# A change to a kernel

A Trainium2 kernel in raw Bass for eight cores. Each change is traced through the code before it is run; then its result is given, and at the end why.

## The inputs

From the reference program:

~~~python
D_MODEL = 1024
BATCH = 8
SEQ = 2048
DEPTH = 2
CHUNK = 64
N_MIXERS = 2
N_ATTN_LAYERS = (DEPTH + 1) // 2
N_LRU_LAYERS = DEPTH // 2
N_HEADS = 16
HEAD_DIM = D_MODEL // N_HEADS
LEFT_CHUNKS = 8
BAND_CHUNKS = LEFT_CHUNKS + 1
MAX_REL_DIST = 128
LRU_WIDTH = D_MODEL
LRU_BLOCKS = 16
LRU_BLOCK_W = LRU_WIDTH // LRU_BLOCKS
LRU_C = 8.0
CONV_WIDTH = 4
D_FF = 2816
NORM_EPS = 1e-6
MASK_VALUE = -1e30
kernel_name = "hybrid_chunked_attn_rglru_macaron"
def setup_inputs(seed: int = 0) -> dict:
    key = jax.random.key(seed)
    ks = jax.random.split(key, 24)
    na, nl = N_ATTN_LAYERS, N_LRU_LAYERS
    u = jax.random.uniform(ks[20], (nl, LRU_WIDTH), jnp.float32, minval=0.9, maxval=0.999)
    s_lam = u ** (1.0 / LRU_C)
    lam = jnp.log(s_lam) - jnp.log1p(-s_lam)
    return {
        "x": _normal(ks[0], (BATCH, SEQ, D_MODEL), 1.0),
        "norm_ffn_pre": 1.0 + _normal(ks[1], (DEPTH, D_MODEL), 0.1),
        "ffn_pre_w_in": _normal(ks[2], (DEPTH, D_MODEL, 2 * D_FF), D_MODEL ** -0.5),
        "ffn_pre_w_out": _normal(ks[3], (DEPTH, D_FF, D_MODEL), D_FF ** -0.5),
        "norm_mix": 1.0 + _normal(ks[4], (DEPTH, D_MODEL), 0.1),
        "norm_ffn_post": 1.0 + _normal(ks[5], (DEPTH, D_MODEL), 0.1),
        "ffn_post_w_in": _normal(ks[6], (DEPTH, D_MODEL, 2 * D_FF), D_MODEL ** -0.5),
        "ffn_post_w_out": _normal(ks[7], (DEPTH, D_FF, D_MODEL), D_FF ** -0.5),
        "attn_w_in": _normal(ks[8], (na, D_MODEL, 3 * D_MODEL), D_MODEL ** -0.5),
        "attn_q_gain": 1.0 + _normal(ks[9], (na, HEAD_DIM), 0.1),
        "attn_k_gain": 1.0 + _normal(ks[10], (na, HEAD_DIM), 0.1),
        "attn_rel_bias": _normal(ks[11], (na, N_HEADS, 2 * MAX_REL_DIST + 1), 0.5),
        "attn_w_out": _normal(ks[12], (na, D_MODEL, D_MODEL), D_MODEL ** -0.5),
        "lru_w_in": _normal(ks[13], (nl, D_MODEL, 2 * LRU_WIDTH), D_MODEL ** -0.5),
        "lru_conv_w": _normal(ks[14], (nl, CONV_WIDTH, LRU_WIDTH), CONV_WIDTH ** -0.5),
        "lru_conv_b": _normal(ks[15], (nl, LRU_WIDTH), 0.02),
        "lru_w_a": _normal(ks[16], (nl, LRU_BLOCKS, LRU_BLOCK_W, LRU_BLOCK_W), LRU_BLOCK_W ** -0.5),
        "lru_b_a": _normal(ks[17], (nl, LRU_WIDTH), 0.1),
        "lru_w_x": _normal(ks[18], (nl, LRU_BLOCKS, LRU_BLOCK_W, LRU_BLOCK_W), LRU_BLOCK_W ** -0.5),
        "lru_b_x": _normal(ks[19], (nl, LRU_WIDTH), 0.1),
        "lru_lambda": lam,
        "lru_w_out": _normal(ks[21], (nl, LRU_WIDTH, D_MODEL), LRU_WIDTH ** -0.5),
    }
~~~

## The kernel

This version passes the check below. Parts that the changes do not touch are left out, as marked.

~~~python
import contextlib
import numpy as np
import concourse.bass as bass
import concourse.mybir as mybir
from concourse.bass_utils import run_bass_kernel_spmd
F32 = mybir.dt.float32
BF16 = mybir.dt.bfloat16
AF = mybir.ActivationFunctionType
ALU = mybir.AluOpType
D = 1024
SEQ = 2048
NB = 8
NCH = 8
NT = 4
TT = 512
DFF = 2816
NF = 22
EPS = 1e-6
NHEAD = 16
NSLOT = 10
TAILJ = 20
ENGS = ("pe", "act", "dve", "pool", "sp")
PLAN = [
# ... lines 24 to 38 left out
LRU_X = {
# ... lines 40 to 47 left out
    def __init__(self, name=""):
        self.name = name
        self.last_w = None
        self.readers = []
class Op:
    __slots__ = ("eng", "fn", "idx", "deps", "needs_inc", "inc_val", "is_dma", "dma_sem_id", "dma_val")
    def __init__(self, eng, fn, is_dma=False):
        self.eng = eng
        self.fn = fn
        self.idx = -1
        self.deps = []
        self.needs_inc = False
        self.inc_val = 0
        self.is_dma = is_dma
        self.dma_sem_id = None
        self.dma_val = 0
class Prog:
    def __init__(self):
        self.ops = {e: [] for e in ENGS}
        self.pending = {e: [] for e in ENGS}
        self.dma_counts = []
    def new_dma_sem(self):
        self.dma_counts.append(0)
        return len(self.dma_counts) - 1
# ... lines 72 to 96 left out
    def op(self, eng, fn, reads=(), writes=(), extra=()):
        self.pending[eng].extend(extra)
        return self._add(Op(eng, fn), list(reads), list(writes))
    def dma(self, eng, fn, sem_id, reads=(), writes=(), extra=()):
        op = Op(eng, fn, is_dma=True)
        op.dma_sem_id = sem_id
        self.dma_counts[sem_id] += 16
        op.dma_val = self.dma_counts[sem_id]
        self.pending[eng].extend(extra)
        return self._add(op, list(reads), list(writes))
    def barrier(self, engs=("pe", "act", "dve")):
        lasts = [self.ops[e][-1] for e in engs if self.ops[e]]
        for e in engs:
            self.pending[e].extend(lasts)
    def emit(self, nc, final_wait_ops=()):
# ... lines 112 to 123 left out
        with contextlib.ExitStack() as st:
            esem = {e: st.enter_context(nc.semaphore("s_" + e)) for e in ENGS}
            dsem = [st.enter_context(nc.semaphore("d_%d" % i)) for i in range(nd)]
            block = st.enter_context(nc.Block())
            def run(e, eng):
                waited_e = {x: 0 for x in ENGS}
                waited_d = [0] * nd
                for op in self.ops[e]:
                    waits = []
                    for d in op.deps:
# ... lines 134 to 137 left out
                        else:
                            if d.eng == e and e == "pe":
                                continue
                            if waited_e[d.eng] < d.inc_val:
                                waits.append((esem[d.eng], d.inc_val))
                                waited_e[d.eng] = d.inc_val
                    best = {}
                    for sem, val in waits:
                        k = id(sem)
                        if k not in best or best[k][1] < val:
                            best[k] = (sem, val)
                    waits = list(best.values())
                    embed = None
                    if waits and not op.is_dma:
                        embed = waits.pop()
                    for sem, val in waits:
                        eng.wait_ge(sem, val)
                    ins = op.fn(eng)
                    if embed is not None:
                        ins._wait_ge(embed[0], embed[1])
                    if op.is_dma:
                        ins.then_inc(dsem[op.dma_sem_id], 16)
                    elif op.needs_inc:
                        ins.then_inc(esem[e], 1)
                if e == "sp":
# ... lines 163 to 167 left out
            def _(eng):
                run("sp", eng)
            @block.tensor
            def _(eng):
                run("pe", eng)
            @block.scalar
            def _(eng):
                run("act", eng)
            @block.vector
            def _(eng):
                run("dve", eng)
            @block.gpsimd
            def _(eng):
                run("pool", eng)
CV_GAIN = 0
CV_QG = 48
CV_KG = 49
CV_CW = 50
CV_CB = 82
CV_BA = 90
CV_BX = 98
CV_LAM = 106
CV_C = 114
NCV = 130
DC_NEGC = 64
NDC = 80
class Builder:
    def __init__(self, n_sub=6):
# ... lines 196 to 199 left out
        dt = nc.dram_tensor
        self.xT_d = dt("xT", [D, SEQ], F32, kind="ExternalInput").ap()
        self.cvec_d = dt("cvec", [128, NCV], F32, kind="ExternalInput").ap()
        self.fwin_d = dt("ffn_win", [4, NF, 128, 2048], F32, kind="ExternalInput").ap()
        self.fwout_d = dt("ffn_wout", [4, DFF, D], F32, kind="ExternalInput").ap()
        self.awin_d = dt("attn_win", [8, 128, 3072], F32, kind="ExternalInput").ap()
        self.awout_d = dt("attn_wout", [D, D], F32, kind="ExternalInput").ap()
        self.bias_d = dt("bias_tab", [8, 128, 512], F32, kind="ExternalInput").ap()
        self.lwin_d = dt("lru_win", [8, 128, 2048], F32, kind="ExternalInput").ap()
        self.lbd_d = dt("lru_bd", [128, 2048], F32, kind="ExternalInput").ap()
        self.lwout_d = dt("lru_wout", [D, D], F32, kind="ExternalInput").ap()
        self.out_d = dt("outT", [D, SEQ], F32, kind="ExternalOutput").ap()
        total = nc.sbuf_bytes_remaining
        nbytes = (total // 64) * 64 - 64
        self.arena_t = nc.alloc_sbuf_tensor("arena", [128, nbytes // 2], BF16)
        self.arena_bytes = nbytes
        self.off = 0
        self.pall = nc.alloc_psum_tensor("ps", [128, 8 * 512], F32)
        self.psum = [self.pall[:, i * 512:(i + 1) * 512] for i in range(8)]
        self.ps_t = [T("ps%d" % i) for i in range(8)]
        self.xT = self.alloc([128, NCH, SEQ], F32)
        self.x_t = [[T() for _ in range(NT)] for _ in range(NCH)]
        self.hT = self.alloc([128, NCH, SEQ], BF16)
        self.h_t = [[T() for _ in range(NT)] for _ in range(NCH)]
        self.cv = self.alloc([128, NCV], F32)
        self.cv_t = T("cv")
        self.dc = self.alloc([128, NDC], F32)
        self.dc_t = T("dc")
        self.ones = self.alloc([128, 128], BF16)
        self.bones = self.alloc([128, 128], BF16)
        self.const_t = T("consts")
        self.rs2 = self.alloc([128, 2 * TT], F32)
        self.rs = [self.rs2[:, 0:TT], self.rs2[:, TT:2 * TT]]
        self.rs_t = [T(), T()]
        self.NSQ = 2
        self.sq = [self.alloc([128, TT], BF16) for _ in range(self.NSQ)]
        self.sq_t = [T() for _ in range(self.NSQ)]
        self.sq_cnt = 0
        self.rs_cnt = 0
        self.WAflat = self.alloc([128, 3 * 3072], BF16)
        self.WA = [self.WAflat[:, i * 3072:(i + 1) * 3072] for i in range(3)]
        self.WA_t = [T() for _ in range(3)]
        self.WA_sem = [self.P.new_dma_sem() for _ in range(3)]
        self.NWB = NSLOT
        self.WBflat = self.alloc([128, self.NWB * 1024], BF16)
        self.WBall = self.WBflat.rearrange("p (a b) -> p a b", a=self.NWB)
        self.WB_t = [T() for _ in range(self.NWB)]
        self.WB_sem = [self.P.new_dma_sem() for _ in range(self.NWB)]
        self.bias_sem = self.P.new_dma_sem()
        self.norm_done = set()
        self.slots = self.alloc([128, NSLOT, SEQ], BF16)
        self.slot_t = [[T() for _ in range(NT)] for _ in range(NSLOT)]
        self.arena_base = self.off
        self.off = self.arena_base + 24576
        self.sg = [self.alloc([128, TT], BF16) for _ in range(2)]
        self.sg_t = [T(), T()]
        self.sem_c = self.P.new_dma_sem()
        self.sem_x = [self.P.new_dma_sem() for _ in range(NCH)]
        self.sem_x0 = [self.P.new_dma_sem() for _ in range(NCH)]
        self.x_last = []
        self.sem_o = self.P.new_dma_sem()
        self.sem_misc = self.P.new_dma_sem()
        self.wa_cnt = 0
        self.wb_extra = []
        self.out_ops = []
    def alloc(self, shape, dtype):
        esz = 4 if dtype == F32 else 2
        n = 1
        for s in shape[1:]:
            n *= s
        nb = n * esz
        off = self.off
        self.off = (off + nb + 63) // 64 * 64
        assert self.off <= self.arena_bytes, ("SBUF overflow", self.off, self.arena_bytes)
        v = self.arena_t[:, off // 2: off // 2 + nb // 2]
        if dtype == F32:
            v = v.bitcast(F32)
        if len(shape) == 3:
            v = v.rearrange("p (a b) -> p a b", a=shape[1])
        elif len(shape) == 4:
            v = v.rearrange("p (a b c) -> p a b c", a=shape[1], b=shape[2])
        return v
    def start_next(self):
        self.need = next(self.nxt) if self.nxt is not None else None
    def pull(self, tmax, cnt=99):
        while cnt > 0 and self.need is not None and self.need <= tmax:
            self.need = next(self.nxt, None)
            cnt -= 1
    def mm(self, bank, out_ap, lhsT, rhs, start, stop, reads):
        self.P.op("pe", lambda e: e.matmul(out_ap, lhsT, rhs, start=start, stop=stop),
                  reads=reads, writes=[self.ps_t[bank]])
    def act(self, out, in_, func, reads, writes, scale=None, bias=None):
        kw = {}
        if scale is not None:
            kw["scale"] = scale
        if bias is not None:
            kw["bias"] = bias
        self.P.op("act", lambda e: e.activation(out=out, in_=in_, func=func, **kw), reads=reads, writes=writes)
    def stt(self, out, in0, scalar, in1, op0, op1, reads, writes):
        self.P.op("dve", lambda e: e.scalar_tensor_tensor(out=out, in0=in0, scalar=scalar, in1=in1, op0=op0, op1=op1),
                  reads=reads, writes=writes)
    def tt(self, out, in0, in1, op, reads, writes, eng="dve"):
        self.P.op(eng, lambda e: e.tensor_tensor(out=out, in0=in0, in1=in1, op=op), reads=reads, writes=writes)
    def ts(self, out, in0, s1, s2, op0, op1, reads, writes, eng="dve"):
        if op1 is None:
            self.P.op(eng, lambda e: e.tensor_scalar(out=out, in0=in0, scalar1=s1, scalar2=None, op0=op0),
                      reads=reads, writes=writes)
        else:
            self.P.op(eng, lambda e: e.tensor_scalar(out=out, in0=in0, scalar1=s1, scalar2=s2, op0=op0, op1=op1),
                      reads=reads, writes=writes)
    def cvcol(self, c, n=1):
        return self.cv[:, c:c + n]
    def dccol(self, c, n=1):
        return self.dc[:, c:c + n]
    def init(self):
        P = self.P
        P.dma("sp", lambda e: e.dma_start(out=self.cv, in_=self.cvec_d), self.sem_c, writes=[self.cv_t])
        for t in range(NT):
            grp = []
            for c in range(NCH):
                grp.append(P.dma("sp", lambda e, c=c, t=t: e.dma_start(out=self.xT[:, c, t * TT:(t + 1) * TT],
                                                                        in_=self.xT_d[c * 128:(c + 1) * 128, t * TT:(t + 1) * TT]),
                                 self.sem_x0[c] if t == 0 else self.sem_x[t], writes=[self.x_t[c][t]]))
            self.x_last.append(grp[-1])
            if t > 0:
                for op in grp:
                    op.dma_val = grp[-1].dma_val
        ct = [self.const_t]
        P.op("dve", lambda e: e.memset(self.ones, 1.0), writes=ct)
        P.op("dve", lambda e: e.memset(self.bones, 0.0), writes=ct)
        P.op("dve", lambda e: e.memset(self.bones[0:64, 0:64], 1.0), writes=ct)
        P.op("dve", lambda e: e.memset(self.bones[64:128, 64:128], 1.0), writes=ct)
        rd = [self.cv_t, self.dc_t]
        wr = [self.dc_t]
        lam = self.cvcol(CV_LAM, 8)
        s0 = self.dc[:, 40:48]
        s1 = self.dc[:, 48:56]
        s2 = self.dc[:, 56:64]
        cl = self.dc[:, 8:16]
        self.ts(self.dc[:, 0:1], self.cvcol(CV_KG), 8.0, None, ALU.mult, None, rd, wr)
        self.ts(self.dc[:, DC_NEGC:DC_NEGC + 16], self.cvcol(CV_C, 16), -1.0, None, ALU.mult, None, rd, wr)
        self.ts(s1, lam, -1.0, None, ALU.mult, None, rd, wr)
        self.tt(s0, s1, lam, ALU.max, rd, wr)
        self.act(s0, s0, AF.Exp, rd, wr, scale=-1.0)
        self.ts(s1, s0, 1.0, None, ALU.add, None, rd, wr)
        self.act(s2, s1, AF.Ln, rd, wr)
        self.ts(s1, s1, -1.0, 1e-30, ALU.add, ALU.max, rd, wr)
        P.op("dve", lambda e: e.reciprocal(out=s1, in_=s1), reads=rd, writes=wr)
        self.tt(s2, s2, s0, ALU.mult, rd, wr)
        self.tt(s2, s2, s1, ALU.mult, rd, wr)
        self.ts(s0, lam, -1.0, 0.0, ALU.mult, ALU.max, rd, wr)
        self.tt(s2, s2, s0, ALU.add, rd, wr)
        self.ts(cl, s2, -8.0, None, ALU.mult, None, rd, wr)
        self.ts(self.dc[:, 16:24], cl, 0.5, None, ALU.mult, None, rd, wr)
        self.ts(self.dc[:, 24:32], self.cvcol(CV_BA, 8), 0.5, None, ALU.mult, None, rd, wr)
        self.ts(self.dc[:, 32:40], self.cvcol(CV_BX, 8), 0.5, None, ALU.mult, None, rd, wr)
    def nS(self, n, t, c):
        k = self.sq_cnt % self.NSQ
        self.sq_cnt += 1
        self.sq_of[c] = k
        self.act(self.sq[k], self.xT[:, c, t * TT:(t + 1) * TT], AF.Square, [self.x_t[c][t]], [self.sq_t[k]])
    def nM(self, c, sb=6):
        k = self.sq_of[c]
        self.mm(sb, self.psum[sb], self.ones, self.sq[k], c == 0, c == NCH - 1, [self.sq_t[k], self.const_t])
    def nF(self, sb=6, rb=7):
        r = self.rs_cnt % 2
        self.rs_cnt += 1
        self.act(self.rs[r], self.psum[sb], AF.Ln, [self.ps_t[sb]], [self.rs_t[r]], scale=1.0 / D, bias=EPS)
        self.act(self.psum[rb], self.rs[r], AF.Exp, [self.rs_t[r]], [self.ps_t[rb]], scale=-0.5)
    def nA(self, n, t, c, rb=7):
        tsl = slice(t * TT, (t + 1) * TT)
        self.stt(self.hT[:, c, tsl], self.xT[:, c, tsl], self.cvcol(CV_GAIN + n * 8 + c), self.psum[rb],
                 ALU.mult, ALU.mult, [self.x_t[c][t], self.ps_t[rb], self.cv_t], [self.h_t[c][t]])
    def norm_ops(self, n, t, sb=6, rb=7):
        def sm(c):
            self.nS(n, t, c)
            self.nM(c, sb)
        ops = [lambda c=c: sm(c) for c in range(NCH)]
        ops.append(lambda: self.nF(sb, rb))
        ops += [lambda c=c: self.nA(n, t, c, rb) for c in range(NCH)]
        return ops
    def last_tile(self, n, chunk, micro, sb=6, rb=7):
        t = NT - 1
        per = (len(micro) + 6) // 7 if micro else 0
        todo, out = [], []
        def roll(k):
            while todo and k > 0:
                if len(out) == 2:
                    self.nM(out.pop(0), sb)
                self.nS(n, t, todo[0])
                out.append(todo.pop(0))
                k -= 1
        for c in range(NCH):
            chunk(c)
            if n is None:
                continue
            for _ in range(per):
                if micro:
                    micro.pop(0)()
            todo.append(c)
            if len(micro) <= NCH + 1:
                roll(2)
        if n is None:
            return
        while micro:
            micro.pop(0)()
        roll(NCH)
        self.pull(-1)
        self.pull(2, 1)
        while out:
            self.nM(out.pop(0), sb)
        self.nF(sb, rb)
        for c in range(4):
            self.nA(n, t, c, rb)
        self.pull(2, 2)
        for c in range(4, 8):
            self.nA(n, t, c, rb)
        self.pull(2)
    def ffn(self, fi, n):
        P = self.P
        sg, sg_t = self.sg, self.sg_t
        wa_slot = {}
        def load_win(j, extra=()):
            s = self.wa_cnt % 3
            self.wa_cnt += 1
            wa_slot[j] = s
            P.dma("pool", lambda e: e.dma_start(out=self.WA[s][:, 0:2048], in_=self.fwin_d[fi, j], max_dma_last_dim=4096),
                  self.WA_sem[s], writes=[self.WA_t[s]], extra=extra)
        def load_wout(rows, ex=()):
            for j in rows:
                s = j % NSLOT
                P.dma("pool", lambda e, s=s, j=j: e.dma_start(out=self.WBall[:, s, :], in_=self.fwout_d[fi, j * 128:(j + 1) * 128, :],
                                                                max_dma_last_dim=4096),
                      self.WB_sem[s], writes=[self.WB_t[s]], extra=list(self.wb_extra) + list(ex))
        first_phase = (fi == 0)
        if first_phase:
            for j in range(3):
                load_win(j, extra=[self.x_last[j - 1]] if j > 0 else ())
        else:
            load_win(0)
            yield -1
            load_win(1)
        cnt = [0, 0]
        ub = {}
        def U_(j, t):
            s = wa_slot[j]
            w = self.WA[s][:, 0:2048].rearrange("p (k m) -> p k m", k=8)
            b = cnt[0] % 2
            cnt[0] += 1
            ub[(j, t)] = b
            tsl = slice(t * TT, (t + 1) * TT)
            for kc in range(NCH):
                self.mm(b, self.psum[b], w[:, kc, 0:128], self.hT[:, kc, tsl], kc == 0, kc == NCH - 1,
                        [self.WA_t[s], self.h_t[kc][t]])
        def G_(j, t):
            s = wa_slot[j]
            w = self.WA[s][:, 0:2048].rearrange("p (k m) -> p k m", k=8)
            b = ub[(j, t)]
            tsl = slice(t * TT, (t + 1) * TT)
            for kc in range(NCH):
                self.mm(2 + b, self.psum[2 + b], w[:, kc, 128:256], self.hT[:, kc, tsl], kc == 0, kc == NCH - 1,
                        [self.WA_t[s], self.h_t[kc][t]])
            self.act(sg[b], self.psum[b], AF.Silu, [self.ps_t[b]], [sg_t[b]])
            self.tt(self.slots[:, j % NSLOT, tsl], sg[b], self.psum[2 + b], ALU.mult,
                    [sg_t[b], self.ps_t[2 + b]], [self.slot_t[j % NSLOT][t]])
        def UG(j, tiles=range(NT)):
            for t in tiles:
                U_(j, t)
                G_(j, t)
            if j + 3 < NF and NT - 1 in tiles:
                load_win(j + 3)
        def OUT(rows, t, c):
            tsl = slice(t * TT, (t + 1) * TT)
            b = 4 + cnt[1] % 2
            cnt[1] += 1
            for j in rows:
                s = j % NSLOT
                self.mm(b, self.psum[b], self.WBall[:, s, c * 128:(c + 1) * 128], self.slots[:, s, tsl],
                        j == rows[0], j == rows[-1], [self.WB_t[s], self.slot_t[s][t]])
            self.stt(self.xT[:, c, tsl], self.psum[b], 0.5, self.xT[:, c, tsl], ALU.mult, ALU.add,
                     [self.ps_t[b], self.x_t[c][t]], [self.x_t[c][t]])
        if not first_phase:
            for t in range(NT):
                yield t
                if t == 0:
                    load_win(2)
                U_(0, t)
                yield t
                G_(0, t)
            load_win(3)
            load_wout((0, 1))
        if first_phase:
            sqw = [[self.WBflat[:, (8 * u + c) * TT:(8 * u + c + 1) * TT] for c in range(NCH)] for u in range(2)]
            sqw_t = [[T() for _ in range(NCH)] for _ in range(2)]
            def squares(t):
                for c in range(NCH):
                    self.act(sqw[t % 2][c], self.xT[:, c, t * TT:(t + 1) * TT], AF.Square, [self.x_t[c][t]], [sqw_t[t % 2][c]])
            def sums(t):
                for c in range(NCH):
                    self.mm(6, self.psum[6], self.ones, sqw[t % 2][c], c == 0, c == NCH - 1, [sqw_t[t % 2][c], self.const_t])
                self.nF()
                for c in range(NCH):
                    self.nA(n, t, c)
            def U(j, t):
                UG(j, (t,))
            squares(0)
            sums(0)
            squares(1)
            U(0, 0)
            U(1, 0)
            sums(1)
            squares(2)
            U(0, 1)
            U(1, 1)
            sums(2)
            squares(3)
            U(2, 0)
            U(2, 1)
            sums(3)
            sq_last = P.ops["pe"][-1]
            U(0, 2)
            U(1, 2)
            U(0, 3)
            U(1, 3)
            U(2, 2)
            U(2, 3)
            load_wout(range(0, 10), [sq_last])
        plan = {5: range(0, 5), 10: range(5, 10), 15: range(10, 15)}
        for j in range(3 if first_phase else 1, TAILJ):
            UG(j)
            if j in plan:
                for t in range(NT):
                    for c in range(NCH):
                        OUT(plan[j], t, c)
            if not first_phase and j <= 4:
                load_wout((2 * j, 2 * j + 1))
            if 5 <= j and j + 5 < NF and j < 17:
                load_wout((j + 5,))
        rows = range(15, NF)
        nn = self.next_norm
        self.start_next()
        for t in range(NT):
            micro = self.norm_ops(nn, t - 1) if nn is not None and t > 0 else []
            for j in range(TAILJ, NF):
                for f in (U_, G_):
                    f(j, t)
                    for _ in range(2):
                        if micro:
                            micro.pop(0)()
            if micro:
                micro.pop(0)()
            if t == NT - 1:
                self.pull(-1)
            if t < NT - 1:
                for c in range(NCH):
                    OUT(rows, t, c)
                    if micro:
                        micro.pop(0)()
                    if nn is None:
                        self.store_tile(c, t)
            else:
                def chunk(c):
                    OUT(rows, NT - 1, c)
                    if nn is None:
                        self.store_tile(c, NT - 1)
                self.last_tile(nn, chunk, micro)
    def attention(self, n):
        P = self.P
        self.off = self.arena_base
        attnT = self.slots
        at_t = self.slot_t
        qT = [self.alloc([128, SEQ], BF16), self.slots[:, 8, :]]
        kT = [self.alloc([128, SEQ], BF16), self.slots[:, 9, :]]
        q_t = [[T() for _ in range(NT)], self.slot_t[8]]
        k_t = [[T() for _ in range(NT)], self.slot_t[9]]
        wa0 = self.wa_cnt
        self.wa_cnt = wa0 + 9
        def wsl(p):
            return (wa0 + p) % 3
        raw = [self.alloc([128, 2, TT], F32) for _ in range(2)]
        raw_t = [[T(), T()], [T(), T()]]
        expB = [self.alloc([128, 2, 256], BF16) for _ in range(2)]
        eb_t = [T(), T()]
        bsrc = self.alloc([128, 2, 256], F32)
        bs_t = T()
        rsn = self.alloc([128, TT], F32)
        rsn_t = T()
        Osb = self.alloc([128, TT], F32)
        Osb_t = T()
        E = [self.WBflat[:, j * 1024:(j + 1) * 1024].rearrange("p (h q) -> p h q", h=2) for j in (8, 9)]
        E.append(self.alloc([128, 2, TT], BF16))
        E_t = [T() for _ in range(3)]
        sq0_t = [T(), T()]
        Ex_t = [[self.WB_t[8]], [self.WB_t[9]], []]
        NE = 3
        NV = 4
        Vall = self.WBflat[:, 0:8 * 1024].rearrange("p (v k c) -> p v k c", v=NV, k=16)
# ... lines 597 to 599 left out
        def load_pair(i):
            s = wsl(i)
            P.dma("pool", lambda e: e.dma_start(out=self.WA[s], in_=self.awin_d[i], max_dma_last_dim=4096),
                  self.WA_sem[s], writes=[self.WA_t[s]])
        def load_bias(i, extra=()):
            P.dma("sp", lambda e: e.dma_start(out=bsrc, in_=self.bias_d[i]), self.bias_sem, writes=[bs_t], extra=extra)
        def conv_bias(i):
            for hh in range(2):
                self.act(expB[i % 2][:, hh, :], bsrc[:, hh, :], AF.Exp, [bs_t, self.dc_t], [eb_t[i % 2]],
                         bias=self.dccol(DC_NEGC + 2 * i + hh))
            P.op("dve", lambda e: e.memset(expB[i % 2][64:128, :, 0:64], 0.0), writes=[eb_t[i % 2]])
            if i + 1 < 8:
                load_bias(i + 1)
# ... lines 613 to 620 left out
        def P1(p, t, which, bank, half=None):
# ... lines 622 to 624 left out
            tsl = slice(t * TT, (t + 1) * TT)
            for kc in (range(NCH) if half is None else range(4 * half, 4 * half + 4)):
                self.mm(bank, self.psum[bank], w[:, kc, which * 128:(which + 1) * 128], self.hT[:, kc, tsl],
                        kc == 0, kc == NCH - 1, [self.WA_t[s], self.h_t[kc][t]])
            if half == 0:
                return
            if p == 0:
                self.act(raw[r][:, which, :], self.psum[bank], AF.Copy, [self.ps_t[bank]], [raw_t[r][which]])
            else:
                P.op("dve", lambda e: e.tensor_copy(out=raw[r][:, which, :], in_=self.psum[bank]),
                     reads=[self.ps_t[bank]], writes=[raw_t[r][which]])
            sqb, sqt = (E[2][:, which, :], sq0_t[which]) if p == 0 else (self.sq[which], self.sq_t[which])
            self.tt(sqb, raw[r][:, which, :], raw[r][:, which, :], ALU.mult, [raw_t[r][which]], [sqt], eng="pool")
        def P2s(p, t, which, bank):
            sqb, sqt = (E[2][:, which, :], sq0_t[which]) if p == 0 else (self.sq[which], self.sq_t[which])
            self.mm(bank + which, self.psum[bank + which], self.bones, sqb, True, True,
                    [sqt, self.const_t])
        def P2f(p, t, bank):
            r = t % 2
            tsl = slice(t * TT, (t + 1) * TT)
            self.act(rs2, self.pall[:, bank * 512:(bank + 2) * 512], AF.Ln, [self.ps_t[bank], self.ps_t[bank + 1]],
                     self.rs_t, scale=1.0, bias=64.0 * EPS)
            self.act(rs2, rs2, AF.Exp, self.rs_t, self.rs_t, scale=-0.5)
            self.stt(qT[p % 2][:, tsl], raw[r][:, 0, :], qg, rs2v[:, 0, :], ALU.mult, ALU.mult,
                     [raw_t[r][0], self.rs_t[0], self.cv_t], [q_t[p % 2][t]])
            self.stt(kT[p % 2][:, tsl], raw[r][:, 1, :], kg8, rs2v[:, 1, :], ALU.mult, ALU.mult,
                     [raw_t[r][1], self.rs_t[1], self.dc_t], [k_t[p % 2][t]])
        def P2(p, t, bank):
            P2s(p, t, 0, bank)
            P2s(p, t, 1, bank)
            P2f(p, t, bank)
        def V(p, kt, bank):
            sa, sb = wsl(p), wsl(p + 1)
            lo, hi = min(sa, sb), max(sa, sb)
            d = hi - lo
            t = kt // 4
# ... lines 661 to 673 left out
        def F(p, t, which):
            r = t % 2
            bank = 6 + which
            tsl = slice(t * TT, (t + 1) * TT)
            self.act(self.psum[bank], self.psum[bank], AF.Ln, [self.ps_t[bank]], [self.ps_t[bank]], scale=1.0, bias=64.0 * EPS)
            self.act(self.rs[which], self.psum[bank], AF.Exp, [self.ps_t[bank]], [self.rs_t[which]], scale=-0.5)
            dst, dst_t, sc, sc_t = (qT, q_t, qg, self.cv_t) if which == 0 else (kT, k_t, kg8, self.dc_t)
            self.stt(dst[p % 2][:, tsl], raw[r][:, which, :], sc, self.rs[which], ALU.mult, ALU.mult,
                     [raw_t[r][which], self.rs_t[which], sc_t], [dst_t[p % 2][t]])
# ... lines 683 to 700 left out
        def after(x):
            t, which = seq0[x]
            P2s(0, t, which, 4)
            if which == 1:
                P2f(0, t, 4)
# ... lines 706 to 735 left out
        def load_out_w(i):
            if i < 6:
                dst = self.WBall[:, i, :]
                wt, sem = self.WB_t[i], self.WB_sem[i]
            else:
                dst = self.WA[wsl(5)][:, (i - 6) * 1024:(i - 5) * 1024]
                wt, sem = self.WA_t[wsl(5)], self.WA_sem[wsl(5)]
            P.dma("pool", lambda e: e.dma_start(out=dst, in_=self.awout_d[i * 128:(i + 1) * 128, :], max_dma_last_dim=4096),
                  sem, writes=[wt])
            out_w[i] = dst
            out_wt[i] = wt
        def out_chunk(t, c, bank, half=None):
            tsl = slice(t * TT, (t + 1) * TT)
            for i in (range(8) if half is None else range(4 * half, 4 * half + 4)):
                self.mm(bank, self.psum[bank], out_w[i][:, c * 128:(c + 1) * 128], attnT[:, i, tsl], i == 0, i == 7,
                        [out_wt[i], at_t[i][t]])
            if half == 0:
                return
            self.tt(self.xT[:, c, tsl], self.psum[bank], self.xT[:, c, tsl], ALU.add,
                    [self.ps_t[bank], self.x_t[c][t]], [self.x_t[c][t]])
# ... lines 756 to 806 left out
        LA = 2
        OUT_AT = {(6, 4): 6, (6, 8): 7, (6, 12): 0, (6, 16): 1, (6, 20): 2, (6, 24): 3, (7, 2): 4, (7, 3): 5}
# ... lines 809 to 836 left out
        nn = self.next_norm
        self.start_next()
        self.pull(-1)
        micro = []
# ... lines 841 to 850 left out
    def lru(self, n):
        P = self.P
        self.off = self.arena_base
        self.phase_lasts = [P.ops["pe"][-1]]
        H = 2 * TT
# ... lines 856 to 868 left out
        RING = {}
        RING_t = {}
# ... lines 871 to 878 left out
        def buf(nm, k):
            i = k % len(RING[nm])
            return RING[nm][i], RING_t[nm][i]
        def load_bd(c, extra=()):
            b = c % 2
            P.dma("sp", lambda e: e.dma_start(out=bd[b], in_=lbd[:, c, :, :]), bd_sem[b], writes=[bd_t[b]], extra=extra)
# ... lines 885 to 887 left out
        def load_w(c):
            s = (wa0 + c) % 3
            P.dma("pool", lambda e: e.dma_start(out=self.WA[s][:, 0:2048], in_=self.lwin_d[c], max_dma_last_dim=4096),
                  self.WA_sem[s], writes=[self.WA_t[s]])
            slots[c] = s
# ... lines 893 to 902 left out
        GB = [self.ps_t[2:4], self.ps_t[4:6]]
        def proj(k, col, pb, halves=(0, 1)):
            c, m = units[k]
            s = slots[c]
            w = self.WA[s][:, 0:2048].rearrange("p (k m) -> p k m", k=8)
            wt = self.WA_t[s]
            for hf in halves:
                t = 2 * m + hf
                tsl = slice(t * TT, (t + 1) * TT)
                for kc in range(NCH):
                    self.mm(pb + hf, self.psum[pb + hf], w[:, kc, col:col + 128], self.hT[:, kc, tsl], kc == 0, kc == NCH - 1,
                            [wt, self.h_t[kc][t]])
        def XB(k, halves=(0, 1)):
            proj(k, 0, 0, halves)
        def GM(k, halves=(0, 1)):
            proj(k, 128, 2 + 2 * (k % 2), halves)
        def GELU(k):
            i = k % 2
            self.act(gw[i], g2[i], AF.Gelu_apprx_tanh, GB[i], gw_t[i])
        def CONV0(k):
            c, m = units[k]
            xc, xct = buf("xc", k)
            self.act(xc, xb2, AF.Identity, XBk + [self.cv_t], [xct], scale=self.cvcol(CV_CW + 24 + c), bias=self.cvcol(CV_CB + c))
# ... lines 926 to 959 left out
        def EXP2(k):
            c, m = units[k]
            tha, that = buf("tha", k)
            Ab, Abt = buf("Ab", k)
            cl = self.dccol(8 + c)
            self.act(Ab, tha, AF.Exp, [that, self.dc_t], [Abt], scale=cl, bias=cl)
        def EXP1(k):
            c, m = units[k]
            tha, that = buf("tha", k)
            hcl = self.dccol(16 + c)
            self.act(tha, tha, AF.Exp, [that, self.dc_t], [that], scale=hcl, bias=hcl)
        def MIN(k):
            Ab, Abt = buf("Ab", k)
            self.ts(Ab, Ab, 1.0, None, ALU.min, None, [Abt], [Abt])
        def SQ(k):
            Ab, Abt = buf("Ab", k)
            self.act(Ab, Ab, AF.Sqrt, [Abt], [Abt], scale=-0.25, bias=0.25)
        def MUL1(k):
            xc, xct = buf("xc", k)
            thx, thxt = buf("thx", k)
            self.stt(thx, thx, 1.0, xc, ALU.add, ALU.mult, [thxt, xct], [thxt])
        def MUL2(k):
            Ab, Abt = buf("Ab", k)
            thx, thxt = buf("thx", k)
            self.tt(thx, thx, Ab, ALU.mult, [thxt, Abt], [thxt], eng="pool")
        def SCAN(k):
            c, m = units[k]
            tha, that = buf("tha", k)
            thx, thxt = buf("thx", k)
            hb, hbt = buf("Ab", k)
            if m == 0:
                P.op("dve", lambda e: e.tensor_tensor_scan(out=hb, data0=tha, data1=thx, initial=0.0,
                                                           op0=ALU.mult, op1=ALU.add),
                     reads=[that, thxt], writes=[hbt])
                P.op("dve", lambda e: e.tensor_copy(out=carry[:, 0:1], in_=hb[:, H - 1:H]), reads=[hbt], writes=[carry_t])
            else:
                P.op("dve", lambda e: e.tensor_tensor_scan(out=hb, data0=tha, data1=thx,
                                                           initial=carry[:, 0:1], op0=ALU.mult, op1=ALU.add),
                     reads=[that, thxt, carry_t], writes=[hbt])
        def Y(k):
            c, m = units[k]
            hb, hbt = buf("Ab", k)
            i = k % 2
            self.tt(yT[:, c, m * H:(m + 1) * H].rearrange("p (a b) -> p a b", a=2), gw[i],
                    hb.rearrange("p (a b) -> p a b", a=2), ALU.mult, gw_t[i] + [hbt],
                    [y_t[c][2 * m], y_t[c][2 * m + 1]], eng="pool")
        for f, need in ((lambda: XB(0, (0,)), 0), (lambda: XB(0, (1,)), 1), (lambda: GM(0), 1), (lambda: GM(1, (0,)), 2)):
            yield need
# ... lines 1008 to 1012 left out
        out_wt = [T() for _ in range(8)]
        out_rd = [[out_wt[i]] + ([self.WA_t[(wa0 + 5) % 3]] if i in (1, 2) else [self.WA_t[(wa0 + 6) % 3]] if i in (3, 4) else []) for i in range(8)]
        xr, xrt = buf("thx", 12)
        tr, trt = buf("thx", 13)
# ... lines 1017 to 1022 left out
        def load_out(rows, sem):
            grp = []
            for i in rows:
# ... lines 1026 to 1029 left out
                ex = list(self.phase_lasts)
                if tr_ is not None:
                    ex += ([tr_.last_w] if tr_.last_w is not None else []) + list(tr_.readers)
                grp.append(P.dma("pool", lambda e, dst=dst, i=i: e.dma_start(out=dst, in_=self.lwout_d[i * 128:(i + 1) * 128, :], max_dma_last_dim=4096),
                                 osem[sem], writes=wr, extra=ex))
            for op in grp:
                op.dma_val = grp[-1].dma_val
        def omm(t, c, bank, rng):
            tsl = slice(t * TT, (t + 1) * TT)
            for i in rng:
                self.mm(bank, self.psum[bank], out_w[i][:, c * 128:(c + 1) * 128], yT[:, i, tsl], i == 0, i == 7,
                        out_rd[i] + [y_t[i][t]])
        def oadd(t, c, bank):
            tsl = slice(t * TT, (t + 1) * TT)
            self.tt(self.xT[:, c, tsl], self.psum[bank], self.xT[:, c, tsl], ALU.add,
                    [self.ps_t[bank], self.x_t[c][t]], [self.x_t[c][t]])
        stage = {"XBa": lambda k: XB(k, (0,)), "XBb": lambda k: XB(k, (1,)), "CONV0": CONV0, "CONV": CONV,
                 "BDa": lambda k: BD(k, (0,)), "BDb": lambda k: BD(k, (1,)),
                 "GMa": lambda k: GM(k, (0,)), "GMb": lambda k: GM(k, (1,)), "GELU": GELU, "EXP2": EXP2, "MIN": MIN,
                 "EXP1": EXP1, "SQ": SQ, "MUL1": MUL1, "MUL2": MUL2, "SCAN": SCAN, "Y": Y}
        pulled = {("XBa", 0), ("XBb", 0), ("GMa", 0), ("GMb", 0), ("GMa", 1)}
        events = sorted((k // 2 + LRU_X[nm][k % 2], i, nm, k) for k in range(nu) for i, nm in enumerate(stage)
                        if (nm, k) not in pulled)
        load_out((0,), 0)
        done_ = set()
        lds = [((1, 2), 1, [("GMb", 11), ("XBb", 11)]), ((3, 4), 2, [("GMb", 13), ("XBb", 13)]),
               ((5, 6), 3, [("SCAN", 12)]), ((7,), 4, [("SCAN", 13)])]
        nload = 3
        for _, _, nm, k in events:
            stage[nm](k)
            done_.add((nm, k))
            if nload < NCH and ("GMb", 2 * nload - 5) in done_ and ("XBb", 2 * nload - 5) in done_:
                load_w(nload)
                nload += 1
            if lds and all(x in done_ for x in lds[0][2]):
                load_out(*lds.pop(0)[:2])
        k0, k1 = nu - 2, nu - 1
        obank = [0, 1, 6, 7, 2, 3, 4, 5]
        for c in range(8):
            omm(0, c, obank[c], range(0, 7))
        for c in range(8):
            omm(0, c, obank[c], range(7, 8))
            oadd(0, c, obank[c])
        self.wb_extra = [P.ops[e][-1] for e in ("act", "dve", "pool")]
        nn = self.next_norm
        self.start_next()
        cnt = 0
        def ochunk(t, c):
            bank = ochunk_cnt[0] % 4
            ochunk_cnt[0] += 1
            omm(t, c, bank, range(8))
            oadd(t, c, bank)
        ochunk_cnt = [0]
        for t in range(1, NT):
            micro = self.norm_ops(nn, t - 1, *((6, 7) if t % 2 else (4, 5))) if nn is not None else []
            if t < NT - 1:
                for c in range(NCH):
                    ochunk(t, c)
                    for _ in range(3):
                        if micro:
                            micro.pop(0)()
            else:
                self.last_tile(nn, lambda c: ochunk(NT - 1, c), micro, 4, 5)
    def store_tile(self, c, t):
        tsl = slice(t * TT, (t + 1) * TT)
        op = self.P.dma("sp", lambda e: e.dma_start(out=self.out_d[c * 128:(c + 1) * 128, tsl], in_=self.xT[:, c, tsl]),
                        self.sem_o, reads=[self.x_t[c][t]])
        self.out_ops.append(op)
        self.stored.add((c, t))
    def finish(self):
        P = self.P
        for t in range(NT):
            for c in range(NCH):
                if (c, t) not in self.stored:
                    self.store_tile(c, t)
        for op in self.out_ops:
            op.dma_val = self.out_ops[-1].dma_val
        P.emit(self.nc, final_wait_ops=self.out_ops)
    def build(self):
        self.init()
        subs = [self.ffn(0, 0), self.attention(1), self.ffn(1, 2),
                self.ffn(2, 3), self.lru(4), self.ffn(3, 5)]
        self.stored = set()
        self.sq_of = {}
        for k in range(self.n_sub):
            last = k + 1 >= self.n_sub
            self.next_norm = None if last else k + 1
            self.nxt = None if last else subs[k + 1]
            self.need = None
            for _ in subs[k]:
                pass
        self.finish()
        return self.nc
def prep_shared(inp):
    f32 = np.float32
    cvec = np.zeros((128, NCV), f32)
    norms = [inp["norm_ffn_pre"][0], inp["norm_mix"][0], inp["norm_ffn_post"][0],
             inp["norm_ffn_pre"][1], inp["norm_mix"][1], inp["norm_ffn_post"][1]]
    for n, g in enumerate(norms):
        cvec[:, CV_GAIN + n * 8: CV_GAIN + n * 8 + 8] = np.asarray(g, f32).reshape(8, 128).T
    cvec[:, CV_QG] = np.tile(np.asarray(inp["attn_q_gain"][0], f32), 2)
    cvec[:, CV_KG] = np.tile(np.asarray(inp["attn_k_gain"][0], f32), 2)
# ... lines 1132 to 1138 left out
    def win_tiles(w):
        w = np.asarray(w, f32).reshape(8, 128, 2, NF, 128)
        return np.ascontiguousarray(w.transpose(3, 1, 0, 2, 4)).reshape(NF, 128, 2048)
    ffn_win = np.stack([win_tiles(inp["ffn_pre_w_in"][0]), win_tiles(inp["ffn_post_w_in"][0]),
                        win_tiles(inp["ffn_pre_w_in"][1]), win_tiles(inp["ffn_post_w_in"][1])])
# ... lines 1144 to 1146 left out
    attn_win = np.ascontiguousarray(aw.transpose(3, 1, 0, 2, 4)).reshape(8, 128, 3072)
    rb = np.asarray(inp["attn_rel_bias"][0], f32)
    ko = np.arange(128)[:, None]
    qo = np.arange(256)[None, :]
    rel = np.clip(qo - ko, -128, 128) + 128
    bt = rb[:, rel]
    bias_tab = np.ascontiguousarray(bt.reshape(8, 2, 128, 256).transpose(0, 2, 1, 3)).reshape(8, 128, 512)
    cvec[:, CV_C:CV_C + 16] = rb[:, 256][None, :]
    lw = np.asarray(inp["lru_w_in"][0], f32).reshape(8, 128, 2, 8, 128)
    lru_win = np.ascontiguousarray(lw.transpose(3, 1, 0, 2, 4)).reshape(8, 128, 2048)
    bd = np.zeros((128, 8, 2, 128), f32)
    for si, key in enumerate(("lru_w_a", "lru_w_x")):
        wb = np.asarray(inp[key][0], f32)
        for c in range(8):
            bd[0:64, c, si, 0:64] = wb[2 * c]
            bd[64:128, c, si, 64:128] = wb[2 * c + 1]
    return {
        "cvec": cvec, "ffn_win": ffn_win, "ffn_wout": ffn_wout, "attn_win": attn_win,
        "attn_wout": np.ascontiguousarray(np.asarray(inp["attn_w_out"][0], f32)),
# ... lines 1166 to 1168 left out
_NC_CACHE = {}
def get_nc(n_sub=6):
    if n_sub not in _NC_CACHE:
        _NC_CACHE[n_sub] = Builder(n_sub).build()
    return _NC_CACHE[n_sub]
def kernel(**inputs):
    x = np.asarray(inputs["x"], np.float32)
    shared = prep_shared(inputs)
    in_maps = []
    for b in range(NB):
        m = dict(shared)
        m["xT"] = np.ascontiguousarray(x[b].T)
        in_maps.append(m)
    nc = Builder(6).build()
    res = run_bass_kernel_spmd(nc, in_maps, core_ids=list(range(NB)))
    out = np.stack([np.ascontiguousarray(res.results[b]["outT"].T) for b in range(NB)])
    return out.astype(np.float32)
~~~

## The check

Each version is built for the chip and then run in the instruction-level simulator with its race detector on. The run must end, and the outputs must be finite and agree with the reference within bounds. A version can fail by a data race, a semaphore race, a deadlock, NaN or inf, wrong values, a read of memory that it has not written, or a refusal by the build. The simulator fills memory that was never written with NaN and refuses most reads of bytes that still belong to an earlier tile.

## Change 1, to the kernel above

~~~diff
--- before.py
+++ after.py
@@ -235,7 +235,6 @@
         self.sq = [self.alloc([128, TT], BF16) for _ in range(self.NSQ)]
         self.sq_t = [T() for _ in range(self.NSQ)]
         self.sq_cnt = 0
-        self.rs_cnt = 0
         self.WAflat = self.alloc([128, 3 * 3072], BF16)
         self.WA = [self.WAflat[:, i * 3072:(i + 1) * 3072] for i in range(3)]
         self.WA_t = [T() for _ in range(3)]
@@ -253,6 +252,10 @@
         self.off = self.arena_base + 24576
         self.sg = [self.alloc([128, TT], BF16) for _ in range(2)]
         self.sg_t = [T(), T()]
+        acc0 = (self.arena_base + 20480) // 2
+        self.nq = [self.arena_t[:, acc0 + i * 1024:acc0 + (i + 1) * 1024].bitcast(F32) for i in range(2)]
+        self.nq_t = [T(), T()]
+        self.nq_cnt = 0
         self.sem_c = self.P.new_dma_sem()
         self.sem_x = [self.P.new_dma_sem() for _ in range(NCH)]
         self.sem_x0 = [self.P.new_dma_sem() for _ in range(NCH)]
@@ -358,12 +361,31 @@
         self.sq_cnt += 1
         self.sq_of[c] = k
         self.act(self.sq[k], self.xT[:, c, t * TT:(t + 1) * TT], AF.Square, [self.x_t[c][t]], [self.sq_t[k]])
+    def aS(self, n, t, c):
+        acc, acc_t = self.rs[0], self.rs_t[0]
+        src = self.xT[:, c, t * TT:(t + 1) * TT]
+        if c == 0:
+            self.act(acc, src, AF.Square, [self.x_t[c][t]], [acc_t])
+            return
+        k = self.nq_cnt % 2
+        self.nq_cnt += 1
+        self.act(self.nq[k], src, AF.Square, [self.x_t[c][t]], [self.nq_t[k]])
+        if c < NCH - 1:
+            self.tt(acc, acc, self.nq[k], ALU.add, [acc_t, self.nq_t[k]], [acc_t], eng="pool")
+        else:
+            j = self.sq_cnt % self.NSQ
+            self.sq_cnt += 1
+            self.sum_at = j
+            self.tt(self.sq[j], acc, self.nq[k], ALU.add, [acc_t, self.nq_t[k]], [self.sq_t[j]], eng="pool")
+    def aF(self, n, t, sb=6, rb=7):
+        j = self.sum_at
+        self.mm(sb, self.psum[sb], self.ones, self.sq[j], True, True, [self.sq_t[j], self.const_t])
+        self.nF(sb, rb)
     def nM(self, c, sb=6):
         k = self.sq_of[c]
         self.mm(sb, self.psum[sb], self.ones, self.sq[k], c == 0, c == NCH - 1, [self.sq_t[k], self.const_t])
     def nF(self, sb=6, rb=7):
-        r = self.rs_cnt % 2
-        self.rs_cnt += 1
+        r = 1
         self.act(self.rs[r], self.psum[sb], AF.Ln, [self.ps_t[sb]], [self.rs_t[r]], scale=1.0 / D, bias=EPS)
         self.act(self.psum[rb], self.rs[r], AF.Exp, [self.rs_t[r]], [self.ps_t[rb]], scale=-0.5)
     def nA(self, n, t, c, rb=7):
@@ -378,9 +400,9 @@
         ops.append(lambda: self.nF(sb, rb))
         ops += [lambda c=c: self.nA(n, t, c, rb) for c in range(NCH)]
         return ops
-    def last_tile(self, n, chunk, micro, sb=6, rb=7):
+    def last_tile(self, n, chunk, micro, sb=6, rb=7, skip=0):
         t = NT - 1
-        per = (len(micro) + 6) // 7 if micro else 0
+        per = (len(micro) + 6 - skip) // (7 - skip) if micro else 0
         todo, out = [], []
         def roll(k):
             while todo and k > 0:
@@ -393,11 +415,11 @@
             chunk(c)
             if n is None:
                 continue
-            for _ in range(per):
+            for _ in range(per if c >= skip else 0):
                 if micro:
                     micro.pop(0)()
             todo.append(c)
-            if len(micro) <= NCH + 1:
+            if len(micro) <= NCH + 1 and c >= skip:
                 roll(2)
         if n is None:
             return
@@ -539,15 +561,13 @@
         nn = self.next_norm
         self.start_next()
         for t in range(NT):
-            micro = self.norm_ops(nn, t - 1) if nn is not None and t > 0 else []
+            micro = []
             for j in range(TAILJ, NF):
-                for f in (U_, G_):
-                    f(j, t)
-                    for _ in range(2):
-                        if micro:
-                            micro.pop(0)()
-            if micro:
-                micro.pop(0)()
+                U_(j, t)
+                G_(j, t)
+            if nn is not None and t > 0:
+                self.aF(nn, t - 1)
+                micro = [lambda c=c, t=t: self.nA(nn, t - 1, c) for c in range(NCH)]
             if t == NT - 1:
                 self.pull(-1)
             if t < NT - 1:
@@ -557,6 +577,10 @@
                         micro.pop(0)()
                     if nn is None:
                         self.store_tile(c, t)
+                    elif c > 0:
+                        self.aS(nn, t, c - 1)
+                if nn is not None:
+                    self.aS(nn, t, NCH - 1)
             else:
                 def chunk(c):
                     OUT(rows, NT - 1, c)
@@ -1080,16 +1104,29 @@
             omm(t, c, bank, range(8))
             oadd(t, c, bank)
         ochunk_cnt = [0]
+        self.nq = [RING["Ab"][i][:, 0:TT] for i in range(2)]
+        self.nq_t = RING_t["Ab"][0:2]
+        if nn is not None:
+            for c in range(NCH):
+                self.aS(nn, 0, c)
         for t in range(1, NT):
-            micro = self.norm_ops(nn, t - 1, *((6, 7) if t % 2 else (4, 5))) if nn is not None else []
+            bk = (6, 7) if t % 2 else (4, 5)
+            if nn is not None:
+                todo = [lambda t=t: self.aF(nn, t - 1, *bk)] + [lambda c=c, t=t: self.nA(nn, t - 1, c, bk[1]) for c in range(NCH)]
             if t < NT - 1:
                 for c in range(NCH):
                     ochunk(t, c)
-                    for _ in range(3):
-                        if micro:
-                            micro.pop(0)()
+                    if nn is None:
+                        continue
+                    for _ in range(0 if c < 3 else 2):
+                        if todo:
+                            todo.pop(0)()
+                    if c > 0:
+                        self.aS(nn, t, c - 1)
+                if nn is not None:
+                    self.aS(nn, t, NCH - 1)
             else:
-                self.last_tile(nn, lambda c: ochunk(NT - 1, c), micro, 4, 5)
+                self.last_tile(nn, lambda c: ochunk(NT - 1, c), todo if nn is not None else [], 4, 5, 3)
     def store_tile(self, c, t):
         tsl = slice(t * TT, (t + 1) * TT)
         op = self.P.dma("sp", lambda e: e.dma_start(out=self.out_d[c * 128:(c + 1) * 128, tsl], in_=self.xT[:, c, tsl]),
~~~

### Trace

1. The hunks in order.
 - `__init__`: drops `rs_cnt`; adds `nq` (two fp32 [128,512] views at `arena_base+20480`), `nq_t`, `nq_cnt`.
 - New `aS`: squares on ACT into `rs[0]` or `nq[k]`, adds on Pool, last sum into `sq[j]`. New `aF`: one ones-matmul into bank `sb`, then `nF`. `nF` is pinned to `rs[1]`.
 - `last_tile`: gains `skip`, altering `per` and when `roll` starts.
 - ffn tail: `norm_ops` replaced by `aF` plus eight `nA`; `aS` after each `OUT` for tiles 0 to 2.
 - lru tail: `nq` re-pointed to `RING["Ab"][0:2]`; `aS` for tiles 0 to 2; `aF`/`nA` on banks 6,7 or 4,5; `skip=3`.

2. Byte range of `nq`. `acc0=(arena_base+20480)//2` counts bf16 elements; each view is 1024 of them, 2048 B. The pair covers 20480 to 24576 past `arena_base`, and `sg` starts at 24576. `arena_base` is a multiple of 64, so the fp32 view is aligned. No space is added.

3. Does attention own these bytes meanwhile? Its allocations are: qT 0-4096, kT 4096-8192, raw 8192-16384, expB 16384-18432, bsrc 18432-20480, rsn 20480-22528, Osb 22528-24576, E[2] 24576-26624. So `nq[0]` is rsn and `nq[1]` is Osb, under different tokens. `bsrc`, the buffer that the bias DMA fills early, ends exactly at 20480.

4. Order from ffn(0)'s `nq` to attention. The last use is `aS(nn,2,7)`, a Pool add reading `nq` and writing `sq[j]`. `aF(nn,2)` lists `self.sq_t[j]`, so PE waits for that add, which follows every earlier add and the Squares they read. Attention's projections read `hT` and come later on PE. The printed early stages write raw, E[2], q and k; rsn and Osb belong to later attention work fed by PE. The stage lines that write them are left out, but softmax results cannot exist before those matmuls. The reverse direction (attention's last Osb use, ffn(1)'s tail Square) has the output projection and a whole FFN between: `aS` reads `x_t` from a DVE add fed by PE.

5. ffn(2) into lru has the same overlap. Printed compute stages of lru start from PE products (`XB`, `GM`), later than `aF(nn,2)`. One access differs: `load_bd` is an SP DMA that may be issued within `start_next`, before the tail's `aS` writes. If `bd` lay in 20480-24576, the Squares would overwrite it. The allocation lines are left out, so this stays a residual risk, not a finding.

6. `aS` by hand. c=0: ACT writes `rs[0]`. c=1: `nq[0]`, Pool `acc+=nq[0]`. c=2: `nq[1]`. c=3: `nq[0]` again, whose write waits on the Pool reader through `nq_t[0]`. c=7: Pool writes bf16 `sq[j]`. Seven `nq` uses per tile make the next tile start at k=1, harmless under tokens. Successive Pool adds on acc carry `acc_t`; `run` skips same-engine waits only for `e == "pe"`, so Pool waits on its own semaphore, which covers the warning in the Trainium skill's GPSIMD reference that consecutive Pool instructions are not a barrier. All operands are SBUF, as Pool requires.

7. Values: before, bf16 squares were summed over 64 matmul rows' worth of chunks; now fp32 adds give one value per partition, rounded once to bf16, and `ones` sums over 128 partitions with `start=stop=True`. The bank gets the full sum over 1024 channels. `scale=1/D` still fits. If the Ab ring is bf16, the sum loses some bits but stays near the old accuracy.
 Correction to the wording: before, it was eight matmuls of 128 rows each; the total is the same.

8. Could Pool's queue deadlock? Pool also issues weight DMAs with waits, and now PE waits for Pool adds inside the tail. What sits in front of the adds is what `start_next` emits. For ffn(0), 22 loads leave wa_cnt=22, so `load_pair(0)` takes slot 1, that of j=19, whose readers are already past. j=20 and j=21 sit in slots 2 and 0 and are still to be read, so a correct earlier kernel could not have emitted loads there before the tail. For ffn(1): wa_cnt=53, slot 2, j=19 at 31+19=50, slot 2. For ffn(2): 75 gives slot 0, j=19 at 72, slot 0. `load_win(1)` follows `yield -1`, pulled only at t=3, after the last `aS`. No DMA ahead of an add waits for later PE work.

9. In the lru tail, `start_next` issues `load_win(0)`. Rows 1 to 4 of the output weights live in slots (wa0+5)%3 and (wa0+6)%3 and are read to t=3, so the passing version must send this load to the third slot. Its readers were the projections, all emitted before. The adds then proceed.

10. Lifetime of Ab after lru. `wb_extra` is taken before the new `aS` calls. If Ab lies in WBflat, might ffn(3)'s `load_wout((0, 1))` overwrite it during an add? In front of it on Pool stands `load_win(3)`, on the slot of `load_win(0)`, waiting for readers up to `G_(0,3)`. PE reaches that after `aF(nn,2)`, which waited for the last add, so the stale `wb_extra` does no harm. `sg` writes likewise follow `U_(0,0)`, later on PE than `aF(nn,2)`. Against `Y` and `SCAN`, `nq_t = RING_t["Ab"][0:2]` carries the real tokens. Output rows 5 to 7 appear placed by `xr`/`tr` in thx, not Ab; the exact dst lines are left out.

11. The `sq` rotation: `sum_at=j` must survive until `aF`. In ffn nothing takes an `sq` between `aS(...,7)` and `aF`. In lru, chunks 0 to 2 of tile t call only `aS(t,0)` and `aS(t,1)`, which touch `rs[0]` and `nq`. At t=3, c<3 neither pops nor rolls; at c=3, `aF` is popped before `roll(2)` calls `nS`. `per=(9+6-3)//4=3`, so chunks 3, 4, 5 empty the nine entries.

12. In ffn at t=3, micro is eight `nA`, `per=2`; the old list had 17-9=8 left, the same position. `nM` restarts bank 6 after `nF` read it, by `ps_t[6]`; the next `nF` writes bank 7 after the `nA` readers, by `ps_t[7]`. U/G use 0-3, OUT 4-5, `ochunk` 0-3, so beside these the norm banks stay apart; tile 0's output matmuls in lru also use 4 to 7, ordered against the norms by `ps_t`.

13. `rs`: `nF` on `rs[1]`, acc on `rs[0]`. Attention's `P2f` uses both with `self.rs_t`. In ffn(3) `nn` is None, so no `aS`, `aF` or `nA` runs, and tiles are stored as before. No printed line still uses `rs_cnt`.

14. Weighing: no fault is established. The riskiest new access is ACT's write of `nq` over bytes attention and lru also use; for the compute engines `[self.sq_t[j], self.const_t]` in `aF` closes it, ordering the last Pool read before all later PE work. The unseen placement of lru's `bd` and Ab is what remains open. The forecast is a pass.

Verdict before the run: it passes the check (chance of passing: 80 in 100).

### Result

The version passed the check. It also gave the right result on a Trainium2 chip.

## Why change 1 passed

A near version failed with a data race:

~~~text
RaceCondition: Single-core race (core 0)
WRITE(arena) without proper synchronization with prior op READ(arena) which is Pool instruction #327, but this WRITE is only synchronized with Pool instructions through #326.
Prior Instruction I-18282 :  PL TensorTensor wait:S[s_dve]>=1531 out=[dt.bfloat16@arena_set+87744:[[106368, 128], [1, 1024]]] in=[dt.float32@arena_set+27488:[[53184, 128], [1536, 2], [1, 512]], dt.float32@arena_set+51088:[[53184, 128], [1, 1024]]] op=AluOpType.mult  update:S[s_pool]++1
[cut]
~~~

From that version to this one:

~~~diff
--- before.py
+++ after.py
@@ -1105,4 +1105,6 @@
             oadd(t, c, bank)
         ochunk_cnt = [0]
+        self.nq = [RING["Ab"][i][:, 0:TT] for i in range(2)]
+        self.nq_t = RING_t["Ab"][0:2]
         if nn is not None:
             for c in range(NCH):
~~~

The place that could most easily break is the first `aS` in the lru tail that writes `nq`, the one for chunk 1 (chunk 0 writes `rs[0]`). Its Square is emitted after tile 0's `oadd` calls, and tile 0 needs only the m=0 halves of `yT`. Nothing there waits for the last `Y`.

The near version lacks the two `self.nq = ...` and `self.nq_t = RING_t["Ab"][0:2]` lines, so `nq` stays at `arena_base+20480` with private tokens. Summing the printed allocations puts `arena_base` at 185728, so `nq[0]` covers bytes 206208 to 208256 and `nq[1]` covers 208256 to 210304. The message's prior read, fp32 at element 51088, covers bytes 204352 to 208448 and so overlaps both: an `Ab` buffer under `Y`. Its output, bf16 element 87744, is byte 175488, which is 30720 into `slots`: chunk 7, second half, so likely `Y(15)`, taking `yT` as the slots. The write is cut off; likely it is the ACT Square into `nq`, ordered through Pool #326 but not #327.

Here `nq` is a view of the ring itself and `nq_t` holds the ring's tokens, so each Square into `nq` is ordered after the readers that `Y` left on the buffer it writes. The deciding rule is in the code and borne out by the message: waits follow tokens, so bytes reached under two token sets are unordered unless another chain joins them.

The trace in hindsight. The forecast was right. Step 10 decided it with "`nq_t = RING_t["Ab"][0:2]` carries the real tokens".

Step 7 is false at "summed over 64 matmul rows' worth of chunks": it was eight matmuls over 128 partitions each, as its own correction says.

Step 14 is false where `[self.sq_t[j], self.const_t]` "closes it": that orders later PE work after the adds, but not a Square after `Y(15)`; the ring tokens do that for the Square into the buffer that `Y(15)` reads.

Steps 4, 5, 8, 9 and 10 leaned on left-out lines or on the earlier kernel being correct. The pass settles the `bd` doubt of step 5 for this schedule. The message shows this `Ab` buffer as fp32 and beyond WBflat, which answers the two conditionals in steps 7 and 10 for this buffer.

To carry over. When a change adds scratch at a fixed arena offset that a later phase allocates under other tokens, compute both byte ranges and, where they overlap, check that the first write there waits on the last reader's token or that another chain orders it after that reader, including readers whose results the adjacent work does not need.
